# A change to a kernel

A Trainium2 kernel in raw Bass. Each change is traced through the code before it is run; then its result is given, and at the end why.

## The inputs

From the reference program:

~~~python
D_MODEL = 1024
BATCH = 1
SEQ = 512
DEPTH = 2
GRID_W = 64
Q_BLOCK = 128
RET_CHUNK = 128
NORM_EPS = 1e-6
DIFF_HEADS = 4
DIFF_HEAD_DIM = 64
DIFF_V_DIM = 2 * DIFF_HEAD_DIM
DIFF_WIDTH = DIFF_HEADS * DIFF_V_DIM
PARTIAL_ROT_DIM = DIFF_HEAD_DIM // 4
PARTIAL_ROPE_THETA = 500000.0
RET_HEADS = 4
RET_KEY_DIM = 128
RET_VAL_DIM = 128
RET_WIDTH = RET_HEADS * RET_VAL_DIM
RET_ROPE_THETA = 10000.0
GQA_Q_HEADS = 8
GQA_KV_HEADS = 2
GQA_GROUP = GQA_Q_HEADS // GQA_KV_HEADS
GQA_HEAD_DIM = 64
GQA_WIDTH = GQA_Q_HEADS * GQA_HEAD_DIM
AXIAL_DIM = GQA_HEAD_DIM // 2
AXIAL_ROPE_THETA = 10000.0
N_BRANCHES = 3
BRANCH_WIDTH = 512
D_FF = 4 * D_MODEL
IN_COLS = 7424
CTX_LEN = 256
D_MIX = D_MODEL
F_GROUPS = 4
F_GROUP_DIM = 64
F_WIDTH = F_GROUPS * F_GROUP_DIM
MLA_HEADS = 8
QK_NOPE_DIM = 64
QK_ROPE_DIM = 32
V_HEAD_DIM = 64
MLA_WIDTH = MLA_HEADS * V_HEAD_DIM
Q_LORA_RANK = 256
KV_LORA_RANK = 128
CONV_WIDTH = D_MIX - F_WIDTH - MLA_WIDTH
CONV_KERNEL = 31
N_MOD = 6
EPS = 1e-6
def setup_inputs(seed=0):
    out = dict(first_inputs(seed))
    for name, value in second_inputs(seed + 1).items():
        if name != "x":
            out[name + "_2"] = value
    return out
def setup_inputs(seed=0):
    import zlib
    import numpy as np
    out = dict(_drawn_inputs(seed))
    spreads = {}
    factors = {'diff_q_norm': 5.298,
     'diff_k_norm': 5.998,
     'diff_subln': 5.267,
     'ret_group_norm': 7.385,
     'gqa_q_norm': 8.0,
     'gqa_k_norm': 8.0,
     'ctx_2': 8.0,
     'c_ctx_2': 3.646,
     'b_mod_2': 5.203,
     'norm1_g_2': 8.0,
     'q_norm_g_2': 8.0,
     'w_uq_2': 3.764,
     'kv_norm_g_2': 8.0,
     'b_dw_2': 33.455,
     'conv_ln_g_2': 8.0,
     'conv_ln_b_2': 39.998,
     'norm2_g_2': 3.433}
    for name, (base, spread) in spreads.items():
        noise = np.random.default_rng([zlib.crc32(name.encode()), seed]).standard_normal(out[name].shape)
        drawn = base * np.exp(spread * noise) if base else spread * noise
        out[name] = __import__('jax').numpy.asarray(drawn.astype(out[name].dtype))
    for name, factor in factors.items():
        out[name] = (out[name] * factor).astype(out[name].dtype)
    return out
~~~

## The kernel

This version passes the check below. Parts that the changes do not touch are left out, as marked.

~~~python
import math
from contextlib import ExitStack
import numpy as np
import concourse.bass as bass
from concourse import mybir
F32 = mybir.dt.float32
F32R = mybir.dt.float32r
ACT = mybir.ActivationFunctionType
ALU = mybir.AluOpType
AX = mybir.AxisListType
P = 128
SEQ = 512
# ... lines 13 to 50 left out
class Step:
    def __init__(self, name, width=0, aux=None, branch=None, chunk=None, column=None, columns=None, d=None, dst=None,
                 gain=None, gate_reuse=None, h=None, hd=None, head=None, index=None, jt=None, kind=None, last=None,
                 layer=None, maps=None, n=None, norm=None, pair=None, part=None, qt=None, root=None, rope=None,
                 scale=None, score=None, slot=None, sq=None, t=None, table=None, tap=None, tile=None, tiles=None,
# ... lines 56 to 58 left out
        self.dst, self.gain, self.gate_reuse, self.h, self.hd, self.head = dst, gain, gate_reuse, h, hd, head
        self.index, self.jt, self.kind, self.last, self.layer, self.maps = index, jt, kind, last, layer, maps
        self.n, self.norm, self.pair, self.part, self.qt, self.root = n, norm, pair, part, qt, root
        self.rope, self.scale, self.score, self.slot, self.sq, self.t = rope, scale, score, slot, sq, t
        self.table, self.tap, self.tile, self.tiles, self.use, self.v = table, tap, tile, tiles, use, v
        self.what = what
UNIT_START, UNIT_SPACE = 18, 2.85
MOD_GROUP = 3
BRANCH_TILES = {"diff": (0, 1, 2, 3), "ret": (11, 8, 9, 10), "gqa": (4, 5, 6, 7)}
BRANCH_KINDS = "diff", "ret", "gqa"
RET_UNITS, RET_SCORES = (25, 30), (119.5, 134)
def head_schedule(layer, num):
    events, ends = [], []
    def put(at, name, **more):
        s = Step(name, **more)
        events.append((at, len(events), s))
        return s
    def project(use, columns, **more):
        n = len(ends)
        at, apart = (n, 2) if n < 2 else (PARTS * n, 1)
        whole = Step("project", use=use, columns=columns, layer=layer, **more)
        for i in range(PARTS - 1):
            put(at + apart * i, "part", index=i, head=whole)
        events.append((at + apart * (PARTS - 1), len(events), whole))
        ends.append(at + apart * (PARTS - 1) + 1)
        return ends[-1]
    def rope(dst, slot, table, hd=None, gain=None):
        r = Step("rope", dst=dst, slot=slot, table=table, hd=hd, gain=gain)
        r.normed = gain is not None
        return r
    def turn_about(end, r):
        at = end + 0.5
        if r.gain is not None:
            at = end + 1.5
            put(at, "head_norm", rope=r)
            put(at + 0.4, "head_root", rope=r)
            at += 2.3 if end == ends[0] + 1 else 0
            put(at + 1.6, "head_scale", rope=r)
            at += 2.2
        else:
            at += 1.9
        put(at, "roped", rope=r)
    def value(end, kind, hd=None):
        s = put(end + 1.5, "value_turn", kind=kind, hd=hd)
        put(end + 1.9, "value_turned", head=s)
    def finish(at, att, kind, h):
        if kind == "ret":
            mean = put(at + 2, "ret_mean", head=att)
            put(at + 2.3, "ret_centred", head=mean)
            put(at + 2.6, "ret_square", head=att).mean = mean
        final = put(at + 3.6, "final", head=att)
        put(at + 4, "final_root", head=final)
        put(at + 4.5, "final_scale", head=final)
        put(at + 5, "final_hi", head=final)
        put(at + 5.4, "final_lo", head=final)
    q_gain, k_gain = ROW["gqa_q_norm"] + layer, ROW["gqa_k_norm"] + layer
    for use in ("k", 0, "v", 1, 2, 3):
        if use == "v":
            value(project("value", GQA_V, kind="gqa"), "gqa")
        elif use == "k":
            r = rope("gk", 0, 2, gain=k_gain)
            turn_about(project("normed", GQA_K, kind="gqa", rope=r), r)
        else:
            r = rope("gq", use, 2, gain=q_gain)
            turn_about(project("normed", GQA_Q + 64 * use, kind="pair", rope=r), r)
    diffs, rets = [], []
    for h in range(DIFF_HEADS):
        hd = num["head"]()
        diffs.append(hd)
        for dst, column, name in (("q", DIFF_Q, "diff_q_norm"), ("k", DIFF_K, "diff_k_norm")):
            r = rope(dst, 0, 0, hd, ROW[name] + layer)
            turn_about(project("normed", column + P * h, kind="diff", rope=r), r)
        value(project("value", DIFF_V + P * h, kind="diff"), "diff", hd)
    for h in range(RET_HEADS):
        hd = num["head"]()
        rets.append(hd)
        for dst, column, scale in (("q", RET_Q, 1.0), ("k", RET_K, P ** -0.5)):
            r = rope(dst, 0, 1, hd)
            turn_about(project("plain", column + P * h, kind="ret", rope=r, scale=scale), r)
        value(project("value", RET_V + P * h, kind="ret"), "ret", hd)
        project("swish", RET_G + P * h, kind="ret", hd=hd)
    order = [("gqa", j) for j in range(2)] + [("diff", h) for h in range(DIFF_HEADS)] + [("gqa", 2), ("gqa", 3)]
    for n, (kind, part) in enumerate(order):
        hd = diffs[part] if kind == "diff" else None
        for t in range(4):
            at = UNIT_START + UNIT_SPACE * (4 * n + t)
            unit = put(at, "score", maps=2, qt=t, hd=hd, kind=kind, h=part, layer=layer)
# ... lines 146 to 157 stand in the diff
    for unit in RET_UNITS:
        at = UNIT_START + UNIT_SPACE * unit + 1.05
        starts.append([at, at + 0.3, at + UNIT_SPACE, at + UNIT_SPACE + 0.3])
    for at in RET_SCORES:
        starts.append([at + 1.4 * t for t in range(4)])
    for h, places in enumerate(starts):
        at = places[0]
        made = put(at - 3, "decay", h=h, layer=layer, hd=rets[h])
        put(at - 2.4, "decay_exp", head=made)
        for t in range(4):
            unit = put(places[t], "ret_score", jt=t, hd=rets[h], head=made)
            put(places[t] + 0.3, "ret_weigh", score=unit)
        att = put(at + 6.5, "attend", hd=rets[h], kind="ret", h=h, layer=layer)
        put(at + 6.9, "attended", head=att)
        finish(at + 6.5, att, "ret", h)
    def between_units(at, place):
        n = max(0, math.ceil((at - place - UNIT_START) / UNIT_SPACE))
        return UNIT_START + UNIT_SPACE * n + place if n < 32 and at > UNIT_START else at
    for n in range(len(ends)):
        put(between_units(PARTS * n + 3, 1.0), "hi", index=n)
        put(between_units(PARTS * n, 1.8), "lo", index=n)
    at = ends[-1]
    for pair in range(KT // 2):
        for i, n in enumerate((0, 2, 1)):
            branch = put(at, "branch", n=n, pair=pair)
            for t in range(2):
                put(at + PARTS * (t + 1), "gate", n=n, index=i, pair=pair, t=t, d=2 * pair + t, head=branch)
            at += 3 * PARTS
    return [s for _, _, s in sorted(events, key=lambda e: e[:2])]
def number_steps(order, num, last):
    for s in order:
        name = s.name
        if name == "part" and s.index == 0:
            s.head.chunk, s.head.tile = num["chunk"](), num["tile"]()
        elif name == "project":
            if s.use in ("normed", "plain"):
                s.rope.n, s.rope.tile = num["rope"](), s.tile
            if s.use == "normed":
                s.rope.sq = num["sq"]()
            if s.use == "value":
                s.earlier_turn, last["value_tile"] = last["value_turn"], s.tile
            if s.use == "swish":
                s.swish, s.earlier_tile = num["swish"](), last["swish_tile"]
                last["swish_tile"] = s.tile
        elif name == "head_norm":
            s.rope.sum_aux = num["aux"]()
        elif name == "head_root":
            s.rope.root = num["root"]()
        elif name == "roped":
            r = s.rope
            r.rot = num["rot"]()
            r.rot_in = num["rot_in"](len(SWAPS[r.table])) + len(SWAPS[r.table])
            r.free_after = 0 if r.hd is None else last.get(("scored", r.hd - 2), 0)
            place = (r.dst, r.slot) if r.hd is None else r.hd
            last["ropes", place] = r.rot + 1
        elif name == "value_turn":
            s.turn, s.tile = num["turn"](), last["value_tile"]
            last["value_turn"] = s.turn
            s.free_after = -1 if s.hd is None else last.get(("attend", s.hd - 2), -1)
        elif name == "decay":
            s.n, s.units = num["decay"](), last.get("ret_unit", -1)
        elif name == "score":
            s.unit = num["unit"](2)
            if s.kind == "gqa":
                s.ropes_done = max(last["ropes", ("gk", 0)], last["ropes", ("gq", s.h)])
            else:
                s.ropes_done = last["ropes", s.hd]
                last["scored", s.hd] = s.unit + 2
        elif name == "peak":
            s.score.max = num["max"](2)
        elif name == "softmax":
            s.earlier_turn = max(last.get(("turned", (s.score.unit + m) % 4), -1) for m in range(2))
        elif name == "weigh":
            s.score.w = num["w"](2 if s.score.kind == "gqa" else 1)
        elif name == "turn":
            s.turn = num["turn"]()
            for m in (s.index,) if s.score.kind == "gqa" else range(2):
                last["turned", (s.score.unit + m) % 4] = s.turn
        elif name == "turned":
            s.free_after = last.get("gqa_att" if s.score.kind == "gqa" else "own_att", -1)
            s.head.score.last_turn = s.head.turn
        elif name == "ret_score":
            s.unit, s.ropes_done = num["unit"](), last["ropes", s.hd]
            s.free_after = last.get("own_att", -1)
            last["scored", s.hd] = last["ret_unit"] = s.unit + 1
            last["ret_units"] = last.get("ret_units", [])[-1:] + [s.unit]
        elif name == "attend":
            s.att, s.last_turn = num["attend"](), num["turn"].n - 1
            last["gqa_att" if s.kind == "gqa" else "own_att"] = s.att
            if s.kind == "gqa":
                s.gqa = num["gqa"]()
                last["gqa_free"] = s.att + 1
            else:
                last["attend", s.hd] = s.att
            if s.kind == "ret":
                s.units = last["ret_units"]
        elif name == "attended":
            if s.head.kind != "gqa":
# ... lines 256 to 292 left out
def mixer_schedule(last):
# ... lines 294 to 326 left out
    def turned(h, i):
# ... lines 328 to 330 left out
    for h in range(MLA_HEADS - 1):
        if h:
            order.append(Step("mla_out", h=h - 1, width=width))
        for i in range(t_units + 1):
# ... lines 335 to 342 left out
            if i < t_units:
                order.append(turned(h, i))
# ... lines 345 to 363 left out
    for i in range(t_units):
        order += [turned(h, i), *settle(h - 1, i)]
# ... lines 366 to 371 left out
def number_mixer(order, num, mark):
    for s in order:
# ... lines 374 to 390 left out
        elif s.name == "key_rotate":
            s.source, s.conv = mark["kr", 0], num["conv_in"].n
            s.key_rope, s.turned = num["key_rope"](), num["mla_turned"].n
# ... lines 394 to 396 left out
        elif s.name == "head_key":
            mark["key", s.h] = s.tile
            s.turned, s.round = num["mla_turned"].n, num["key_round"]()
# ... lines 400 to 402 left out
        elif s.name == "query_round":
            s.round, s.rope, s.turned = num["query_round"](), mark["mla_rope", s.h], num["mla_turned"].n
# ... lines 405 to 418 left out
        elif s.name == "mla_turned":
            s.turned, s.row_tile = num["mla_turned"](), mark["row_tile", s.h]
            s.rounds, s.key_tile = mark["query_round", s.h] + 1, mark["key", s.h]
            s.free_after = mark.get(("attended", s.index), 0)
            mark["turned", s.index] = s.turned
        elif s.name == "mla_attend":
            s.att, s.turned, s.outs = num["mla_att"](), mark["turned", s.index], num["mla_out"].n
            mark["attended", s.index] = s.att + 1
        elif s.name == "mla_out":
            s.out, s.att = num["mla_out"](), num["mla_att"].n
# ... lines 429 to 448 left out
class Plan:
    def __init__(self):
        num = self.num = {k: Seq() for k in (
            "max head chunk tile rope sq value swish aux root normed rot turn decay unit pair w attend final_sq "
            "conv_in conv_done conv_normed ring y key_rope mla_rope mla_peak mla_column mla_row query_round key_round mla_turned mla_att mla_out mid "
            "rank_normed "
            "gqa rot_in mean split final gate norm norm_tile mlp_tile residual x_turn").split()}
# ... lines 456 to 469 left out
        mark, self.second = {}, []
        for layer in range(DEPTH):
# ... lines 472 to 481 left out
            self.second.append(s)
        self.final = self.norm(KT, "mid", SEQ)
        for parts, after in ((self.layers, self.second[0].norm1), (self.second, self.final)):
# ... lines 485 to 495 left out
def constants():
# ... lines 497 to 503 left out
        for at, ang in blocks:
# ... lines 505 to 511 left out
    row = angles(np.floor(pos / GRID_W), 32, 10000.0)
# ... lines 513 to 521 left out
    ang = np.concatenate([np.floor(pos / GRID_W)[:, None] * inv, (pos % GRID_W)[:, None] * inv], axis=-1)
# ... lines 523 to 534 left out
    second = {"mla_ropes": np.stack([mcos, msin]).astype(f), "mats2": np.stack([np.ones((P, P)), mrot]).astype(f),
              "dft_features": features.astype(f), "dft_positions": np.stack([np.cos(w), -np.sin(w)]).astype(f)}
    return {**second, "ropes": ropes, "mats": mats, "lag": x.astype(f), "halves_mask": mask.astype(f)}
def build(nc, a, out):
    plan = Plan()
    ctx = ExitStack()
    with ctx:
# ... lines 542 to 565 left out
        turn = ExitStack()
# ... lines 567 to 598 left out
        turned = sb("turned", [P, 2, SEQ], scope=head_scope)
        t1, t2 = turned[:, 0], turned[:, 1]
        dlag = turned[:, :, :].rearrange("p a b -> p (a b)")[:, 0:TOEPLITZ]
        probs = sb("probs", [P, 4, SEQ], scope=head_scope)
# ... lines 603 to 622 left out
        turn = ExitStack()
# ... lines 624 to 637 left out
        turn = ExitStack()
# ... lines 639 to 643 left out
        turn = ExitStack()
# ... lines 645 to 650 left out
        turn = ExitStack()
# ... lines 652 to 658 left out
        turn = ExitStack()
# ... lines 660 to 700 left out
        turn_evac, att_free = sem("turn_evac"), sem("att_free")
# ... lines 702 to 704 left out
        max_ready, weights_ready, attended = sem("max_ready"), sem("weights_ready"), sem("attended")
# ... lines 706 to 755 left out
        sixth = 2 * ((plan.second[-1].mlp.tile + KT * QUARTERS * 2 - 2) % 2)
        def token_rows(t):
            first = (4, 6, sixth, 2 - sixth)[t]
            return ps[:, first:first + 2, :].rearrange("p b c -> p (b c)")
# ... lines 760 to 771 left out
        def pieces(width, first=0):
            return [(lo, min(lo + 512, width)) for lo in range(first, width, 512)]
        @block.sync
        def _(sp):
# ... lines 776 to 824 left out
            def mlp_chunks(first, w_in, w_out, w_mod=None, l=0):
                w1 = w_in.rearrange("(k p) c -> p k c", p=P)
                def quarter(q):
                    for half in range(2):
                        with sp.Fori(0, KT // RAW) as i:
                            for n in range(RAW):
                                j = RAW * i + n
                                at = first + KT * half + n
# ... lines 833 to 861 left out
            for s in plan.layers:
                l = s.layer
                def half_chunk(chunk, dst, first, second):
# ... lines 865 to 867 left out
                    sp.dma_start(view[0], first).then_inc(half_in, 16)
                    halves += 1
                    sp.wait_ge(half_in, 16 * halves)
                    sp.dma_start(view[1], second).then_inc(raw_in[r], 16)
# ... lines 872 to 914 left out
            first_in = [step for step in plan.second[0].mixer if step.name == "in"][:HI_AHEAD]
            for step in first_in:
                column_chunk(step.chunk, a["w_in_2"][0], step.column)
            for s in plan.second:
                l = s.layer
                if l:
                    before = plan.second[l - 1]
# ... lines 922 to 952 left out
        def _(pool):
# ... lines 954 to 966 left out
            for s in plan.second:
# ... lines 968 to 971 left out
        def _(pe):
# ... lines 973 to 1081 left out
            for s in plan.layers:
                if s.layer:
                    first_pair(s.norm1)
                for step in s.heads:
# ... lines 1086 to 1113 left out
                    elif step.name == "score":
                        pe.wait_ge(rope_done, step.ropes_done)
                        q, k = (gq[:, step.h], gk) if step.kind == "gqa" else (qb[:, step.hd % 2], kb[:, step.hd % 2])
                        for m in range(2):
                            bank_wait(pe, score_free, step.unit + m)
                        for m in range(2):
                            rows = slice(64 * m, 64 * (m + 1))
                            pe.matmul(ps[:, SCORE + (step.unit + m) % 2], q[rows, P * step.qt:P * (step.qt + 1)], k[rows, :],
                                      start=True, stop=True).then_inc(score_done, 1)
                    elif step.name == "ret_score":
                        if step.jt == 0:
                            pe.wait_ge(rope_done, step.ropes_done)
                        bank_wait(pe, score_free, step.unit)
                        pe.matmul(ps[:, SCORE + step.unit % 2], kb[:, step.hd % 2, P * step.jt:P * (step.jt + 1)],
                                  qb[:, step.hd % 2, :], start=True, stop=True).then_inc(score_done, 1)
                    elif step.name == "turn":
                        pe.wait_ge(weights_ready, step.score.w + step.index + 1)
                        pe.wait_ge(turn_evac, step.turn)
                        for t in range(4):
                            last = pe.transpose(ps[:, TURN, P * t:P * (t + 1)],
                                                probs[:, (step.score.unit + step.index) % 4, P * t:P * (t + 1)], ident[:, :])
                        last.then_inc(turn_done, 1)
                    elif step.name == "attend":
                        if step.kind == "ret":
                            for unit in step.units:
                                bank_done(pe, score_free, unit)
                        else:
                            pe.wait_ge(turn_evac, step.last_turn + 1)
                        if step.att:
                            pe.wait_ge(att_free, step.att)
                        for t in range(4):
                            if step.kind == "gqa":
# ... lines 1146 to 1152 left out
                        last.then_inc(attended, 1)
                    elif step.name == "ret_mean":
                        pe.wait_ge(att_free, step.head.att + 1)
# ... lines 1156 to 1270 left out
            def wide_norm(n):
# ... lines 1272 to 1274 left out
                for lo, hi in pieces(n.width):
                    total = root[:, n.root % 2] if n is plan.second[0].norm1 and lo == 0 else root2[:, lo:hi]
# ... lines 1277 to 1297 left out
            for s in plan.second:
# ... lines 1299 to 1302 left out
                for step in s.mixer:
# ... lines 1304 to 1418 left out
                    elif name == "mla_turned":
# ... lines 1420 to 1424 left out
                        bank_wait(pe, turned_free, step.turned)
                        bank = ps[:, TURNED + step.turned % 2]
# ... lines 1427 to 1438 left out
                    elif name == "mla_attend":
# ... lines 1440 to 1444 left out
                        bank_done(pe, turned_free, step.turned)
# ... lines 1446 to 1583 left out
        def _(act):
# ... lines 1585 to 1619 left out
            def squares(n, first, chunk, dst, src, width):
                def tile_square(i, b):
                    tile, slot = first + b, (n.sq + b) % 2
# ... lines 1623 to 1739 left out
            for s in plan.layers:
# ... lines 1741 to 1749 left out
                for step in s.heads:
# ... lines 1751 to 1779 left out
                    elif step.name == "value_turned":
                        s_ = step.head
                        act.wait_ge(turn_done, s_.turn + 1)
                        if s_.free_after >= 0:
                            act.wait_ge(attended, s_.free_after + 1)
# ... lines 1785 to 1790 left out
                    elif step.name == "softmax":
                        exp_and_log()
                        sc = step.score
                        if step.earlier_turn >= 0:
                            act.wait_ge(turn_done, step.earlier_turn + 1)
                        for m in range(2):
                            u = sc.unit + m
# ... lines 1798 to 1800 left out
                    elif step.name == "turned":
                        act.wait_ge(turn_done, step.head.turn + 1)
                        if step.free_after >= 0:
                            act.wait_ge(attended, step.free_after + 1)
                        dst = gw[step.index] if step.score.kind == "gqa" else wT
                        act.activation(dst[:, :, P * step.score.qt:P * (step.score.qt + 1)],
                                       ps[:, TURN].rearrange("p (t q) -> p t q", t=4), ACT.Copy).then_inc(turn_evac, 1)
                    elif step.name == "attended":
                        att = step.head
                        act.wait_ge(attended, att.att + 1)
                        if att.kind == "gqa":
                            act.activation(bhi[:, BRANCH_TILES["gqa"][att.h]], ps[:, ATT], ACT.Copy).then_inc(gqa_hi, 1)
                        else:
                            if att.kind == "diff":
                                if att.final_sq:
                                    act.wait_ge(fsq_used, att.final_sq)
# ... lines 1817 to 1908 left out
            for s in plan.second:
# ... lines 1910 to 1914 left out
                for step in s.mixer:
# ... lines 1916 to 1972 left out
                    elif name == "head_key":
                        act.wait_ge(ring_done, step.ring + 1)
                        if step.turned:
                            act.wait_ge(mla_turned, step.turned)
                        act.activation(khi[0:64, step.h % 2, :], ring(step.tile)[0:64, 0:ALL], ACT.Copy)\
                            .then_inc(key_round, 1)
                    elif name == "query_round":
                        act.wait_ge(mla_rope, step.rope + 1)
                        if step.turned:
                            act.wait_ge(mla_turned, step.turned)
# ... lines 1983 to 1988 left out
                    elif name == "mla_turned":
                        act.wait_ge(mla_turned, step.turned + 1)
                        if step.free_after:
                            act.wait_ge(mla_attended, step.free_after)
                        bank = ps[:, TURNED + step.turned % 2]
                        dst = wTx[:, step.index] if step.kind == "main" else wTc[:, :, :].rearrange("p k q -> p (k q)")
                        act.activation(dst, bank, ACT.Exp).then_inc(turned_free[step.turned % 2], 1)
                    elif name == "mla_out":
                        act.wait_ge(mla_attended, step.att)
# ... lines 1998 to 2089 left out
            def rows_out(t, turned):
                act.wait_ge(final_root, t // 2 + 1)
                act.wait_ge(final_turned, turned)
# ... lines 2093 to 2112 left out
        def _(dve):
# ... lines 2114 to 2124 left out
            def small_parameters():
# ... lines 2126 to 2143 left out
                for l in range(DEPTH):
                    init = 0.8 - 0.6 * math.exp(-0.3 * l)
# ... lines 2146 to 2233 left out
            for s in plan.layers:
# ... lines 2235 to 2249 left out
                for step in s.heads:
# ... lines 2251 to 2287 left out
                    elif step.name == "decay":
                        f, b = (4 * l + 0) * 2 + step.h, (4 * l + 2) * 2 + step.h
                        link(dve.tensor_scalar(dlag, lag[:, :], 0.0, small[:, b:b + 1], ALU.min, ALU.mult))
                        if step.units >= 0:
                            for unit in (step.units - 2, step.units - 1):
                                bank_done(dve, score_free, unit)
# ... lines 2294 to 2296 left out
                    elif step.name == "peak":
                        sc = step.score
                        for u in range(sc.unit, sc.unit + 2):
# ... lines 2300 to 2302 left out
                    elif step.name == "ret_weigh":
                        sc = step.score
                        if sc.jt == 0:
                            dve.wait_ge(decay_ready, sc.head.n + 1)
                            if sc.free_after >= 0:
                                dve.wait_ge(attended, sc.free_after + 1)
                        dve.wait_ge(score_done, sc.unit + 1)
                        at = P * (3 - sc.jt)
                        dve.tensor_tensor(wT[:, sc.jt], ps[:, SCORE + sc.unit % 2], decay[:, at:at + SEQ], ALU.mult)\
                            .then_inc(score_free[sc.unit % 2], 1)
                    elif step.name == "weigh":
                        sc = step.score
                        us = [u % 4 for u in range(sc.unit, sc.unit + 2)]
                        for u in range(sc.unit, sc.unit + 2):
# ... lines 2317 to 2329 left out
                    elif step.name == "attended" and step.head.kind == "gqa":
                        tile = BRANCH_TILES["gqa"][step.head.h]
                        dve.wait_ge(gqa_hi, step.head.gqa + 1)
# ... lines 2333 to 2398 left out
                def quarter(q, n=None):
# ... lines 2400 to 2412 left out
                    if n is plan.second[0].norm1:
# ... lines 2414 to 2438 left out
                    with dve.Fori(0, KT // RAW) as i:
                        for b in range(RAW):
                            weight_lo(s.mlp.chunk + KT + b + LO_AHEAD, turn + i)
                            dve.wait_ge(chunk_done, 2 * KT * q + RAW * i + (s.mlp.chunk + KT + b + 1))
                            add_tile(s.mlp.tile + b, RAW * i + b, n is plan.second[0].norm1)
# ... lines 2444 to 2514 left out
            for s in plan.second:
                l = s.layer
                dve.memset(cu[:, :, :], 0.0).then_inc(conv_zero, 1)
                if l:
                    wide_norm_in_parts(s.norm1, l, plan.second[l - 1])
# ... lines 2520 to 2524 left out
                for step in s.mixer:
# ... lines 2526 to 2535 left out
                    elif name == "key_rotate":
# ... lines 2537 to 2545 left out
                        if step.turned:
                            dve.wait_ge(mla_turned, step.turned)
# ... lines 2548 to 2734 left out
            def rows_out(t, turned):
                dve.wait_ge(final_root, t // 2 + 1)
                dve.wait_ge(final_turned, turned)
# ... lines 2738 to 2773 left out
~~~

## The check

Each version is built for the chip and then run in the instruction-level simulator with its race detector on. The run must end, and the outputs must be finite and agree with the reference within bounds. A version can fail by a data race, a semaphore race, a deadlock, NaN or inf, wrong values, a read of memory that it has not written, or a refusal by the build. The simulator fills memory that was never written with NaN and refuses most reads of bytes that still belong to an earlier tile.

## Change 1, to the kernel above

~~~diff
--- before.py
+++ after.py
@@ -146,12 +146,13 @@
             put(at + 0.5, "peak", score=unit)
             put(at + 0.9, "softmax", score=unit)
             put(at + 1.7, "weigh", score=unit)
-            for m in range(2 if kind == "gqa" else 1):
-                s = put(at + UNIT_SPACE + 0.05 + 0.7 * m, "turn", score=unit, index=m)
-                put(at + UNIT_SPACE + 0.35 + 0.7 * m, "turned", head=s, score=unit, index=m)
+            first = at + UNIT_SPACE + 0.05
+            for turn in (first, max(first + 0.7, math.floor(first) + 1.01))[:2 if kind == "gqa" else 1]:
+                s = put(turn, "turn", score=unit, index=int(turn > first))
+                put(turn + 0.3, "turned", head=s, score=unit, index=s.index)
         at += UNIT_SPACE + 1.45
         att = put(at, "attend", hd=hd, kind=kind, h=part, layer=layer)
-        put(at + 0.4, "attended", head=att)
+        put(at + 0.02, "attended", head=att)
         if kind == "diff":
             finish(at, att, kind, part)
     starts = []
~~~

### Trace

1. The hunk makes these alterations.
- The second gqa "turn" moves from `first+0.7` to `max(first+0.7, floor(first)+1.01)`. Its "turned" stays 0.3 later, with index 0 or 1 as before. This touches PSUM bank TURN, `probs`, `gw`, `wT`, `turn_done` and `turn_evac`.
- "attended" for gqa and diff moves from `at+0.4` to `at+0.02`. This touches bank ATT, `bhi`, `gqa_hi`, `att_free` and `attended`. The ret branch keeps its own `at + 6.9`.

2. What the times mean: the list is sorted by time, each engine runs its share in that order, and `number_steps` counts in the same order. A cycle therefore needs a wait on something later in the list. Index check: for diff the slice keeps only `first`, so index 0; for gqa the second time exceeds `first`, so index 1.

3. Second turn by number. Unit k starts at 18+2.85k, so `first` = 20.9+2.85k.
- k=0: 20.9 gives max(21.6, 21.01) = 21.6, unchanged.
- k=3: 29.45 gives 30.15, unchanged.
- k=31: 109.25 gives max(109.95, 110.01) = 110.01, with "turned" at 110.31.
A turn moves only if the fraction of `first` is below 0.31, and then by at most 0.31.

4. Can two turns be evacuated in the wrong order? PE waits `turn_evac >= step.turn`, and ACT waits `turn_done >= turn+1`. A value turn at integer+0.5 is evacuated at +0.9. A moved turn sits at .01 and is evacuated at .31, wholly between value pairs. Unmoved turns keep their old positions. The next unit's first turn is 2.85 after this one, while the moved "turned" is at most 1.31 after. The order of turns and evacuations matches.

5. Is `probs` overwritten before the later turn? The next unit uses the other two of four slots. The unit after that has its softmax at start+6.6, against a turn no later than about start+3.91, and `earlier_turn` takes that turn's number. ACT waits `turn_done >= earlier_turn + 1`, which covers the slot.

6. Does the unit's last evacuation precede its attend? Attend is 1.40 after the last `first`, and the moved "turned" at most 1.31 after. For k=31 that is 110.31 against 110.65. `last_turn = num["turn"].n - 1` thus includes it, and PE waits `turn_evac >= last_turn + 1`.

7. The serious question: `last_turn` also counts value turns. If a value turn at x lies just before attend time A and its evacuation x+0.4 falls after A+0.02, ACT would wait in "attended" for an attend that waits for ACT's later evacuation. Formerly A+0.4 exceeded x+0.4 always. Now x in (A-0.38, A) would deadlock.

8. A = 19.45+11.4(n+1): 30.85, 42.25, 53.65, 65.05, 76.45, 87.85, 99.25, 110.65. Value turns have fraction .5, so the dangerous ones are 30.5, 53.5, 87.5 and 110.5, meaning ends 29, 52, 86 and 109. Value projects are numbers 2, 8, 11, 14, 17, 20, 24, 28 and 32, ending at PARTS times 3, 9, 12, 15, 18, 21, 25, 29, 33. The value of PARTS is not printed. For 4: 12, 36, 48, 60, 72, 84, 100, 116, 132. For 2: 6, 18, 24, 30, 36, 42, 50, 58, 66. For 3: 9, 27, 36, 45, 54, 63, 75, 87, 99. None hits. PARTS of 5 would end ret head 2's key at 140, after its scores at 119.5. The cycle does not arise.

9. Work now behind "attended" includes, where a unit follows, the next unit's "weigh" at A+0.25 and, after some attends, a "lo" at A+0.35. The attend needs turns of its own finished units, not that weigh. A "lo" belongs to a chunk for a later project, though its exact lead lies in omitted lines.

10. ATT bank: PE waits `att_free >= step.att`; DVE's gqa read waits `gqa_hi`. Ret attend at 111.05 follows the gqa "attended" at 110.67, so evacuation precedes it in the list. For diff, `fsq_used >= final_sq` refers to a "final" 3.6 after the preceding attend, while diff attends are 11.4 apart.

11. Overwrites of `gw` and `wT` still wait `attended >= free_after + 1`; these numbers are set at "attend", whose times did not move. No new operand or allocation appears.

12. The riskiest access is ACT's earlier "attended" read of ATT against value evacuation; `act.wait_ge(attended, att.att + 1)` orders the data, and the arithmetic of step 8 avoids the cycle. The forecast is a pass, with the residual risk in omitted waits.

Verdict before the run: it passes the check (chance of passing: 88 in 100).

### Result

The version failed with a data race.

~~~text
RaceCondition: Single-core race (core 0)
WRITE(probs) without proper synchronization with prior op READ(probs) which is PE instruction #877, but this WRITE is only synchronized with PE instructions through #870.
Prior Instruction I-3029 :  PE Matmult wait:S[turn_evac]>=41 out=[dt.float32@ps_set+3072:[[4096, 128], [1, 128]]] in=[dt.float32@ident_set:[[128, 128], [1, 128]], dt.float32@probs_set+1536:[[2048, 128], [1, 128]]] start_tensor_calc=True stop_tensor_calc=True is_transpose=True tile_size=(128, 128) tile_position=(0, 0) 
Current Instruction I-16121 : ACT Activation wait:S[max_ready]>=54 out=[dt.float32@probs_set+1536:[[2048, 128], [1, 512]], dt.float32@sums_set+3:[[4, 128], [1, 1]]] in=[dt.float32@ps_set+2560:[[4096, 128], [1, 512]], dt.float32@negmax_set+3:[[4, 128], [1, 1]], 1, 0] func=ActivationFunctionType.Exp  update:S[score_free1]++1
~~~

## Trying a fix

Step 5 is false: ACT's softmax overwrites `probs` slot 3 (offset 1536) while PE's transpose, waiting `turn_evac>=41`, may still read it. `max_ready>=54` fits score unit k=26. The ret scores at 90.3 and 90.6 also take two numbers from `unit`, so k=25 has 50, 51 and k=26 has 54, 55: both use slots 2 and 3. The second turn of k=25 moved from 92.85 to 93.01, past the softmax at 93.0, so `earlier_turn` misses it. Two more ret scores, at 93.15 and 93.45, make k=27 reuse those slots; if `first` floors to 95, k=26's turn at 96.01 misses the softmax at 95.85 too. The turn needs a cap before `first+0.85`, the next softmax. Delaying softmax instead could deadlock: `ret_score` waits for `score_free`, which softmax increments.

~~~diff
--- before.py
+++ after.py
@@ -148,5 +148,5 @@
             put(at + 1.7, "weigh", score=unit)
             first = at + UNIT_SPACE + 0.05
-            for turn in (first, max(first + 0.7, math.floor(first) + 1.01))[:2 if kind == "gqa" else 1]:
+            for turn in (first, min(max(first + 0.7, math.floor(first) + 1.01), first + 0.84))[:2 if kind == "gqa" else 1]:
                 s = put(turn, "turn", score=unit, index=int(turn > first))
                 put(turn + 0.3, "turned", head=s, score=unit, index=s.index)
~~~

The turn now falls at most 0.84 after `first`, so where the slots coincide the next softmax finds it in `earlier_turn`: 92.99 against 93.0 for k=25, and at most 95.84 against 95.85 for k=26. Other late turns keep their move unless the fraction of `first` is below 0.17. Counts and space do not change. The remaining risk is the earlier "attended", whose ACT and DVE waits now precede some "lo" steps and may hide a cycle in left-out lines; a pass is likely. Chance of passing: 86 in 100.

The patched version passed the check.

The pass confirms that the race is gone and that no other fault shows in the check; the patched version was not run on a chip. The patch is a cure: the cap puts the turn ahead of the next softmax, so the wait counts it. It gives up part of the move: k=5 and k=25 stop just short of the integer, at 35.99 and 92.99, and k=6 and k=26, if `first` floors to 38 and 95, stop at 38.84 and 95.84. For k=5 and k=6 no slot coincides, so the cap was not needed there. Delaying the softmax of k=26 would make `ret_score` wait on a later step, which a cycle needs, only if the softmax moved past the ret score at 93.15; a delay to just past 93.01 would not.

## Why change 1 failed

A wait numbered in list order covers only steps that stand earlier in the list: `number_steps` sets `earlier_turn` from `last` when it meets the softmax, so a turn that comes later is not counted. Before the change, `first + 0.7` always lay ahead of the next softmax at `first + 0.85`.

A chip would be open to the same race. Engines synchronize only through semaphores, as the Trainium skill's architecture page states.

The trace in hindsight. Step 5 went wrong: "The next unit uses the other two of four slots" assumed that units advance by two. The printed `s.unit, s.ropes_done = num["unit"](), last["ropes", s.hd]` under `ret_score`, read with `RET_UNITS`, shows otherwise.

Its "`earlier_turn` takes that turn's number" needed the next unit's softmax, at `first + 0.85`, compared with a turn that can reach `first + 1.01`. Step 3 worked out k = 0, 3 and 31, none of which crosses 0.85. Among gqa units, 5, 25 and, unless rounding lowers the floor, 6 and 26 cross it. Units 5 and 6 have no ret scores between them and the next unit, so their slots alternate; 26 was open to the same race as 25, though the message reports only 25.

Step 2 had already said that numbering follows the list. The deadlock that steps 7 and 8 ruled out did not appear: the patched version keeps "attended" at `at + 0.02` and passes. Step 1 also listed `wT` for the moved turn, but a gqa turn is evacuated to `gw` only.

To carry over. When a schedule time moves and waits are numbered in list order, compare the moved step with each step that looks up its number. Compute the slot numbers through any other step that draws from the same counter.
